# Two transformer layers with attention and gated convolutional feed-forward blocks

A Trainium2 kernel in Tile, and a series of changes to it. Each change is traced through the code, then its result is given.

The kernel carries 512 rows of a 1024-wide activation `h` through two layers, each with attention and a gated feed-forward block. `Weights` streams weight pieces from DRAM; its `high` and `low` split a piece into a high and a low part on ScalarE and VectorE, its `take` hands pieces out raw to be split by the caller, and `mm3` multiplies the parts in three TensorE passes. The down projection in `ffn` uses sums of weight blocks that the generator `down_sums` prepares: it loads a pair of row blocks, subtracts on VectorE, and stores the result to `dT[l][j]` some steps later, one step for each `next`. Many on-chip tiles come from shared tags, `t8` with 16 slots, `t4` with 10 and `t2` with 8, and Tile orders their reads, writes and slot reuse. What Python must get right is the number of `next` calls, the piece counters of `Weights`, and the number of tiles alive in each tag.

## The inputs

The reference program's inputs, by name, type and shape:

~~~text
x: float32 [1, 512, 1024]
norm_gains: float32 [2, 4, 1024]
w_qkv_a: float32 [1, 1024, 2304]
w_o_a: float32 [1, 768, 1024]
w_q_b: float32 [1, 1024, 1024]
w_o_b: float32 [1, 1024, 1024]
kv_norm: float32 [1024]
w_kvf: float32 [1024, 2064]
b_f: float32 [16]
w_up: float32 [2, 1024, 5632]
conv_w: float32 [2, 3, 5632]
conv_b: float32 [2, 5632]
w_down: float32 [2, 2816, 1024]
~~~

## The kernel

This version passes the check below. Parts that the changes do not touch are left out, as marked.

~~~python
from contextlib import ExitStack
import concourse.bass as bass
import concourse.tile as tile
from concourse import mybir
from concourse.masks import make_identity
from concourse._compat import with_exitstack
F32 = mybir.dt.float32
F32R = mybir.dt.float32r
BF16 = mybir.dt.bfloat16
AF = mybir.ActivationFunctionType
ALU = mybir.AluOpType
D = 1024
T = 512
NB = 4
KD = D // 128
HD = 64
DFF = 2816
NF = DFF // 128
EPS = 1e-6
NEG = -1e30
BIG = 3.0e38
SEVEN = range(6, 19, 2)
ND = NF // 2
LAST = 3
class Weights:
    def __init__(self, nc, new_raw, new_pair, pieces):
        self.nc, self.new_raw, self.new_pair, self.pieces = nc, new_raw, new_pair, pieces
        self.ahead, self.ahead_dma = 4, 2
        self.raw, self.ready, self.half_done = {}, {}, []
        self.n_dma = self.n_split = self.n_get = 0
    def load(self, n):
        while self.n_dma < min(n, len(self.pieces)):
# ... lines 33 to 37 left out
    def high(self):
        if self.n_split < len(self.pieces):
            self.load(self.n_split + 1 + self.ahead_dma)
            raw, pair = self.raw.pop(self.n_split), self.new_pair()
            self.nc.scalar.copy(pair[:, 0], raw)
            self.half_done.append((raw, pair))
    def low(self):
        if self.half_done:
            raw, pair = self.half_done.pop()
            self.nc.vector.tensor_tensor(pair[:, 1], raw, pair[:, 0].bitcast(F32), ALU.subtract)
            self.ready[self.n_split] = (pair[:, 0], pair[:, 1])
            self.n_split += 1
    def take(self, k):
        self.load(self.n_split + k + self.ahead_dma)
        raws = [self.raw.pop(self.n_split + i) for i in range(k)]
        self.n_split += k
        return raws
    def high_added(self):
        self.load(self.n_split + 1 + self.ahead_dma)
        raw, pair = self.raw.pop(self.n_split), self.new_pair()
        self.nc.scalar.copy(pair[:, 0], raw)
        self.nc.scalar.activation(pair[:, 1], raw, AF.Copy, scale=-1.0)
        self.nc.gpsimd.dma_start(pair[:, 1], raw, accum_op=ALU.add)
        self.ready[self.n_split] = (pair[:, 0], pair[:, 1])
        self.n_split += 1
    def split(self, n):
        while self.n_split < min(n, len(self.pieces)):
            self.high()
            self.low()
    def get(self):
        self.n_get += 1
        self.split(self.n_get + self.ahead - 1)
        return self.ready.pop(self.n_get - 1)
@with_exitstack
def trunk_kernel(ctx, tc, x, norm_gains, w_qkv_a, w_o_a, w_q_b, w_o_b, kv_norm, w_kvf, b_f,
                 w_up, conv_w, conv_b, w_down, rope, out):
    nc = tc.nc
    act, dve, pool, pe, sp = nc.scalar, nc.vector, nc.gpsimd, nc.tensor, nc.sync
    cst = ctx.enter_context(tc.tile_pool(name="cst", bufs=1))
    p8 = ctx.enter_context(tc.tile_pool(name="p8", bufs=16))
    p4 = ctx.enter_context(tc.tile_pool(name="p4", bufs=10))
    p2 = ctx.enter_context(tc.tile_pool(name="p2", bufs=8))
    sml = ctx.enter_context(tc.tile_pool(name="sml", bufs=6))
    psp = ctx.enter_context(tc.tile_pool(name="psp", bufs=8, space=bass.MemoryType.PSUM))
    def t8(shape, dt=F32, name="t8"):
        return p8.tile(shape, dt, tag="t8", name=name)
    def t4(shape, dt=F32, name="t4"):
        return p4.tile(shape, dt, tag="t4", name=name)
    def t2(shape, dt=F32, name="t2"):
        return p2.tile(shape, dt, tag="t2", name=name)
    def bank(shape, name="bank"):
        return psp.tile(shape, F32, tag="ps", name=name)
    def small(n, name):
        return sml.tile([128, n], F32, tag=name, name=name)
    xv, outv = x[0], out[0]
    def cols(w, k0, nk, c0, nc_):
        return w[k0 * 128:(k0 + nk) * 128, c0:c0 + nc_].rearrange("(k p) c -> p k c", p=128)
    wqkv = w_qkv_a[0]
    pieces = []
    def add(f):
        pieces.append(f)
    for g in range(3):
        for s in range(4):
            def f(raw, g=g, s=s):
                v = raw.rearrange("p (k c) -> p k c", k=2)
                return [(v[:, :, 0:256], cols(wqkv, 2 * s, 2, g * 256, 256)),
                        (v[:, :, 256:512], cols(wqkv, 2 * s, 2, 768 + g * 256, 256))]
# ... lines 105 to 111 left out
    def add_rows(w, chunks):
        for kc in chunks:
            add(lambda raw, kc=kc: [(raw, w[kc * 128:(kc + 1) * 128, :])])
    def add_cols(w, c):
        add(lambda raw, c=c: [(raw.rearrange("p (k c) -> p k c", k=8), cols(w, 0, 8, c, 128))])
# ... lines 117 to 128 left out
    for hf in range(2):
        for s in range(4):
            add(lambda raw, hf=hf, s=s: [(raw.rearrange("p (k c) -> p k c", k=2),
                                          cols(w_kvf, 2 * s, 2, 1024 + hf * 512, 512))])
            if hf == 1 and s == 0:
                add_cols(w_q_b[0], 0)
        if hf == 0:
# ... lines 136 to 148 left out
    W = Weights(nc, new_raw, lambda: t8([128, 2, 1024], F32R, name="w"), pieces)
    ctx.enter_context(tc.manual_schedule())
    h = cst.tile([128, NB, D], F32, name="h")
    def load_x(b):
        sp.dma_start(h[:, b, :], xv[b * 128:(b + 1) * 128, :])
    def load_gain(src, name):
        t = t4([128, D], name=name)
        sp.dma_start(t, bass.AP(tensor=src.tensor, offset=src.offset, ap=[[0, 128], [1, D]]))
        return t
    eps_t = cst.tile([128, 1], F32, name="eps_t")
    dve.memset(eps_t, EPS)
    g_row = t4([1, D], name="g_row")
    sp.dma_start(g_row, norm_gains[0:1, 0, :])
    ones = sml.tile([1, 128], F32R, tag="ones", name="ones", bufs=1)
    dve.memset(ones.bitcast(F32), 1.0)
# ... lines 164 to 166 left out
    def warm_up(n):
        for i in range(n):
            pe.matmul(warm, zero[:, 0:128], zero, start=True, stop=True)
# ... lines 170 to 175 left out
    rp = t4([128, 8, 32], name="rope")
    sp.dma_start(rp, rope)
    load_x(3)
    act.activation(sml.tile([128, 1], F32, tag="sd", name="warm"), eps_t, AF.Sqrt)
    ident = cst.tile([128, 128], F32, name="ident")
# ... lines 181 to 190 left out
    mask0 = cst.tile([128, 256], F32, name="mask0")
    mask2 = cst.tile([128, 128], F32, name="mask2")
# ... lines 193 to 197 left out
    same = cst.tile([128, 4], F32, name="same")
# ... lines 199 to 203 left out
    def mm3(o, ah, al, bh, bl, first, last, shared=False):
        pe.matmul(o, ah, bh, start=first, stop=False, skip_group_check=shared)
        pe.matmul(o, ah, bl, start=False, stop=False, skip_group_check=shared)
        pe.matmul(o, al, bh, start=False, stop=last, skip_group_check=shared)
# ... lines 208 to 217 left out
    def normed(b, r, gain):
        xn = t4([128, D], name="xn")
        for s, g in zip(H2, gain):
            dve.scalar_tensor_tensor(xn[:, s], h[:, b, s], r, g, ALU.mult, ALU.mult)
        return xn
    def by_half(gain):
        return [gain[:, s] for s in H2]
    class Mix:
        def __init__(self, gain):
            self.gain, self.st = gain, {}
        def half(self, b, n, hf, o):
            if n == 0:
                self.st[b] = (small(2, "ss"), t4([128, D], name="mix"), small(1, "sd"), small(1, "vr"))
            self.part(b, n, o, H2[hf], n == 1)
# ... lines 232 to 250 left out
    def new_xT(name):
        hi = [t8([128, 4, T], F32R, name=f"{name}h{i}") for i in range(2)]
        lo = [t8([128, 4, T], F32R, name=f"{name}l{i}") for i in range(2)]
        return hi, lo
# ... lines 255 to 263 left out
    def xs(xT, kc, s):
        return xT[0][kc // 4][:, kc % 4, s], xT[1][kc // 4][:, kc % 4, s]
    def feat_mm(w, xT, o, s):
        wh, wl = (t.rearrange("p (k c) -> p k c", k=8) for t in w)
        for kc in range(KD):
            bh, bl = xs(xT, kc, s)
            mm3(o[:, s], wh[:, kc, :], wl[:, kc, :], bh, bl, kc == 0, kc == KD - 1)
    ALL, LO, HI = slice(0, 512), slice(0, 256), slice(256, 512)
    class Proj:
        def __init__(self, KC, R, get_act):
            self.KC, self.R, self.get_act = KC, R, get_act
            self.w, self.banks, self.done = {}, {}, set()
        def weight(self, kc):
            while len(self.w) <= kc:
                self.w[len(self.w)] = W.get()
            return self.w[kc]
# ... lines 280 to 286 left out
        def both(self, kc, b):
            if (kc, b) not in self.done:
                self.done.add((kc, b))
                for hf in range(2):
                    self.step(kc, b, hf)
        def finish(self, bd, ahead, hook=None):
            n = self.KC - self.R
            if hook is None:
# ... lines 295 to 305 left out
            for b in range(NB):
                for hf in range(2):
                    for i in range(self.R):
                        if b == 0 and hf == 0:
                            W.ahead = ahead + self.R - i
                        self.step(n + i, b, hf)
                    bd.half(b, hf, hf, self.banks[b, hf])
            W.ahead = 4
    class Boundary:
        order = (0, 1, 2, 3)
        narrow = False
        def __init__(self, gain_mix, gain_next, name):
            self.mix, self.gain_next, self.name = Mix(gain_mix), gain_next, name
            self.xn, self.r = {}, {}
            self.xT = None
        def half(self, i, n, hf, o):
            b = self.order[i]
            self.mix.half(b, n, hf, o)
            if n == 0:
                if i >= 2:
                    self.transpose(self.order[i - 2])
                if i >= 1:
                    self.norm(self.order[i - 1])
            else:
                self.mix.add(b)
        def norm(self, b):
            self.r[b] = rstd_h(b)
            self.xn[b] = normed(b, self.r[b], by_half(self.gain_next))
        def transpose(self, b):
            if self.xT is None:
                self.xT = new_xT(self.name)
            transpose_in(b, self.xn.pop(b), self.xT)
    class SharedBoundary(Boundary):
        order = (2, 3, 0, 1)
        def __init__(self, gain_mix, gains, name):
            super().__init__(gain_mix, None, name)
            self.gains = gains
        def half(self, i, n, hf, o):
            b = self.order[i]
            self.mix.half(b, n, hf, o)
            if (i, n) == (3, 0):
                self.transpose(self.order[1], lambda: self.norm(self.order[2]))
            elif n == 0 and i >= 1:
                self.norm(self.order[i - 1])
            if n == 1:
                self.mix.add(b)
            if (i, n) == (2, 1):
                self.transpose(self.order[0])
        def norm(self, b):
            self.r[b] = rstd_h(b)
            self.xn[b] = xn = t4([128, D], name="xn")
            dve.tensor_scalar(xn, h[:, b, :], self.r[b], None, ALU.mult)
# ... lines 358 to 379 left out
        def second(self, xT, kc):
            n, g = self.nT[kc // 4][:, kc % 4, :], self.gains[:, 8 + kc:9 + kc]
            hi, lo = xs(xT, kc, ALL)
            act.activation(hi, n, AF.Identity, scale=g)
            dve.scalar_tensor_tensor(lo, n, g, hi.bitcast(F32), ALU.mult, ALU.subtract)
    class Final:
        order = (2, 3, 0, 1)
        narrow = True
        def __init__(self, gain_mix):
            self.mix = Mix(gain_mix)
        def out(self, b):
            self.mix.add(b, H2, lambda s: sp.dma_start(outv[b * 128:(b + 1) * 128, s], h[:, b, s]))
        def half(self, i, n, hf, o):
            self.mix.half(self.order[i], n, hf, o)
            if n:
                self.out(self.order[i])
        def part(self, b, n, o, s):
            self.mix.part(b, n, o, slice(512 + s.start, 512 + s.stop), n == 2)
            if n == 2:
                self.out(b)
# ... lines 400 to 413 left out
    def load_conv(l):
        rows = t2([44, 4, 128], name="cv_rows")
        for j in range(3):
            sp.dma_start(rows[:, j, :], conv_w[l, j].rearrange("(c p) -> c p", p=128))
        sp.dma_start(rows[:, 3, :], conv_b[l].rearrange("(c p) -> c p", p=128))
        return rows
    def conv_columns(rows):
# ... lines 421 to 423 left out
        cp = sml.tile([128, 4, 44], F32, tag="conv", name="conv", bufs=2)
        dve.tensor_copy(cp, pc)
        return cp
    def down_sums(pairs, place, queue, lag, behind):
        live, n = [], len(pairs)
        for i in range(n + lag + behind):
            if i < n:
                l, j = pairs[i]
                a, b = place()
                live.append((a, b))
                r = w_down[l][j * 256:j * 256 + 256, :].rearrange("(c p) d -> c p d", p=128)
                sp.dma_start(a, r[0])
                sp.dma_start(b[:, 0:512], r[1, :, 512:1024])
                sp.dma_start(b[:, 512:1024], r[1, :, 0:512])
            if 0 <= i - lag < n:
                a, b = live[i - lag]
                dve.tensor_tensor(a[:, 0:512], a[:, 512:1024], a[:, 0:512], ALU.subtract)
                dve.tensor_tensor(a[:, 512:1024], b[:, 0:512], a[:, 512:1024], ALU.subtract)
                dve.tensor_tensor(b[:, 0:512], b[:, 0:512], a[:, 0:512], ALU.subtract)
                dve.tensor_tensor(b[:, 512:1024], b[:, 512:1024], b[:, 0:512], ALU.subtract)
            i -= lag + behind
            if i >= 0:
                l, j = pairs[i]
                for q, t in enumerate(live[i]):
                    queue.dma_start(dT[l][j, :, q * 1024:q * 1024 + 1024], t)
            yield
    def in_one():
        t = t8([128, 2, 1024], name="dsums")
        return t[:, 0], t[:, 1]
    def in_two():
        return [t4([128, 1024], name="dsums") for _ in range(2)]
    def ffn(l, bd, cp, nxt, ahead):
# ... lines 456 to 458 left out
        def taps(c, banks, between=None):
            bb = t4([128, 2, T], name="bb")
            for s, ch in ((0, c), (1, NF + c)):
# ... lines 462 to 465 left out
                dve.scalar_tensor_tensor(bb[:, s, 2:], ps[:, :T - 2], cp[:, 0, ch:ch + 1], bb[:, s, 2:],
                                         ALU.mult, ALU.add)
                if s == 0 and between is not None:
                    between()
            return bb
# ... lines 471 to 478 left out
        def glu(c, bb):
            act.activation(bb[:, 0, :], bb[:, 0, :], AF.Gelu_apprx_tanh)
            gated.append((c, bb))
        def post(c, banks, between=None):
            product()
            glu(c, taps(c, banks, between))
        xT = None
        XA, XB = [], []
# ... lines 487 to 504 left out
        def split_pair(pair, src, n=1024):
            act.copy(pair[:, 0, :n], src)
            yield
            dve.tensor_tensor(pair[:, 1, :n], src, pair[:, 0, :n].bitcast(F32), ALU.subtract)
# ... lines 509 to 541 left out
        def weights(c):
            return seven_weights(c) if c in SEVEN else plain_weights(c)
        acts, one, two, raws, later2 = {}, {}, {}, {}, {}
        H = slice(0, 512), slice(512, 1024)
        a11, s1_, s3_, s2_ = (slice(i * 256, i * 256 + 256) for i in range(4))
        def pair_load(j):
            if j < ND:
                acts[j] = k = t8([128, 1024], name="dact")
                sp.dma_start(k[:, 0:512], hD[2 * j])
                sp.dma_start(k[:, s2_], hD[2 * j + 1, :, 256:512])
        def pair_sums(j):
            pair_load(j + 1)
# ... lines 554 to 558 left out
        def pair_highs(j):
            raws[j] = [*W.take(2), acts.pop(j)]
            one[j] = [t8([128, 2, 1024], F32R, name="w") for _ in range(3)]
            for w, r in zip(one[j], raws[j]):
                act.copy(w[:, 0], r)
        def pair_lows(j):
            for w, r in zip(one[j], raws.pop(j)):
                dve.tensor_tensor(w[:, 1], r, w[:, 0].bitcast(F32), ALU.subtract)
        def load_two(j):
            if j < ND:
                later2[j] = k, r4 = t4([128, 768], name="dact2"), t2([128, 512], name="dt4")
                sp.dma_start(k[:, 0:256], sD[j])
                sp.dma_start(k[:, 256:768], hD[2 * j + 1])
                sp.dma_start(r4, dT[l][j, :, 1536:2048])
        def pair_two(j):
            if j >= ND:
# ... lines 575 to 590 left out
        def product_of(o, a, q, w, c, bp, first=False):
            s = slice(q * 256 + bp * 128, q * 256 + bp * 128 + 128)
            mm3(o, a[0][:, s], a[1][:, s], w[0][:, c], w[1][:, c], first, False, True)
        def mul_one(j, bp):
            wa, wb, ac = [(t[:, 0], t[:, 1]) for t in one[j]]
            for key, q, w, c in (((bp, 0), 0, wa, H[0]), ((bp, 1), 3, wb, H[1]),
                                 ((bp + 2, 0), 2, wb, H[0]), ((bp + 2, 1), 1, wa, H[1])):
                if j == 0:
                    db[key] = bank([128, 512], name="acc")
                product_of(db[key], ac, q, w, c, bp, j == 0)
        def combine_one(bp):
            a, b, c, d = db[bp, 0], db[bp, 1], db[bp + 2, 0], db[bp + 2, 1]
            p1, u, u3 = (t2([128, 512], name="dsum") for _ in range(3))
            act.copy(p1, a)
            dve.tensor_tensor(u, b, p1, ALU.add)
            dve.tensor_tensor(c, c, u, ALU.add)
            act.copy(u3, c)
            dve.tensor_tensor(b, d, u, ALU.add)
            dve.tensor_tensor(d, d, u3, ALU.add)
        def p_11(j, bp):
            product_of(db[bp, 0], two[j][0], 1, two[j][1], H[0], bp)
        def p_21(j, bp):
            product_of(db[bp + 2, 0], two[j][0], 2, two[j][2], H[0], bp)
        def p_12(j, bp, part=slice(0, 512)):
            product_of(db[bp, 1][:, part], two[j][0], 0, two[j][1], slice(512 + part.start, 512 + part.stop), bp)
        def p_1(j, bp):
            p_11(j, bp)
            p_12(j, bp)
        def run(steps):
            for _ in steps:
                pass
        def down(nxt, ahead):
            pair_highs(3)
            for bp in range(2):
                for j in range(2):
                    mul_one(j, bp)
            for j in range(1, ND - 2):
                if j > 1:
                    mul_one(j, 0)
                    mul_one(j, 1)
                if j + 3 < ND:
                    pair_sums(j + 3)
                    pair_lows(j + 2)
                    pair_highs(j + 3)
                elif j + 3 == ND:
                    pair_lows(j + 2)
                    load_two(0)
            pair_two(0)
            pair_two(1)
            for bp in range(2):
                for j in (ND - 2, ND - 1):
                    mul_one(j, bp)
                combine_one(bp)
                pair_two(bp + 2)
            one.clear()
            for bp in range(2):
                for j in range(2):
                    p_21(j, bp)
                    p_1(j, bp)
            pair_two(4)
            last = range(ND - LAST, ND)
            for j in range(2, ND - 2):
                for bp in range(2):
                    p_21(j, bp)
                if 2 <= j - 2 < ND - LAST - 2:
                    p_1(j - 2, 0)
                    p_1(j - 2, 1)
                    two.pop(j - 2)
                pair_two(j + 3)
            W.n_get += 3 * ND
            for i, b in enumerate(nxt.order):
                if ahead and i < 3:
                    W.split(W.n_split + 1)
                if b >= 2:
                    nxt.half(i, 0, 1, db[b, 1])
                    for j in range(ND - 2, ND):
                        p_21(j, b - 2)
                    nxt.half(i, 1, 0, db[b, 0])
                    for bp in range(2):
                        p_1(last[0] - 2 + i, bp)
                    continue
                for j in last:
                    p_11(j, b)
                nxt.half(i, 0, 0, db[b, 0])
                if ahead and i == 3:
                    W.split(W.n_split + 1)
                parts = (slice(0, 256), slice(256, 512)) if nxt.narrow and i == NB - 1 else (slice(0, 512),)
                for q, part in enumerate(parts):
                    for j in last:
                        p_12(j, b, part)
                    if len(parts) > 1:
                        nxt.part(b, 1 + q, db[b, 1][:, part], part)
                    else:
                        nxt.half(i, 1, 1, db[b, 1])
        def half_mm(o, w, x, s, start):
            for k in range(4):
                mm3(o, w[:, 0, k, :], w[:, 1, k, :], x[0][:, k, s], x[1][:, k, s], start and k == 0, k == 3, True)
        def up(w, o, kcs):
            wh, wl = (t.rearrange("p (k c) -> p k c", k=8) for t in w)
            for kc in kcs:
                bh, bl = xs(xT, kc, ALL)
                mm3(o, wh[:, kc, :], wl[:, kc, :], bh, bl, kc == 0, kc == KD - 1)
        base = W.n_get
        first = first_products(bd, 4)
        xT = bd.xT
        post(0, first[0:2])
        post(1, first[2:4])
        W.ahead = 1
        W.split(base + 8)
        extra = sums_in()
        begun = None
        before = None
        for c in range(2, NF):
            if c == NF - 4:
                pair_load(0)
            if c == NF - 3:
                sums = down_sums([(l, ND - 2), (l, ND - 1)], in_one, pool, 1, 0)
                next(sums)
            steps = weights(c + 2) if c + 2 < NF else iter(())
            banks = [bank([128, T], name="up") for _ in range(2)]
            if c in SEVEN:
                w = halves.pop(c)
                W.n_get += 2
                x11, x21, x22 = [(xT[0][i], xT[1][i], s) for i, s in ((0, LO), (1, LO), (1, HI))]
                o1, o2, o3, o4 = banks[0][:, LO], banks[0][:, HI], banks[1][:, LO], banks[1][:, HI]
                s1, s12, s17 = (t2([128, 256], name="csum") for _ in range(3))
                def prod(o, a, x, start=False):
                    half_mm(o, w[a], x[0:2], x[2], start)
                prod(o1, "A11", x11, True)
                prod(o2, "S2", (*XB, HI))
                prod(o3, "S3", (*XA, HI), True)
                product()
                bb = taps(*before)
                act.copy(s1, o1)
                next(steps)
                dve.tensor_tensor(s12, o2, s1, ALU.add)
                dve.tensor_tensor(s17, o3, s1, ALU.add)
                glu(before[0], bb)
                prod(o1, "A12", x21)
                prod(o2, "S1", (*XA, LO))
                prod(o3, "A22", (*XB, LO))
                next(steps)
                next(steps, None)
                dve.tensor_tensor(o4, o2, s17, ALU.add)
                begun = W.get(), bank([128, T], name="up")
                up(*begun, range(4))
                prod(o2, "S4", x22)
                next(steps, None)
                dve.tensor_tensor(o3, o3, s12, ALU.add)
                next(steps, None)
                dve.tensor_tensor(o2, o2, s1, ALU.add)
            else:
                for s in range(2):
                    if s == 0 and begun:
                        w, banks[0] = begun
                        up(*begun, range(4, KD))
                        begun = None
                    else:
                        up(W.get(), banks[s], range(KD))
                    if c == NF - 2:
                        next(sums)
                    if s == 0 and before:
                        post(*before, (lambda: pair_lows(0)) if c == NF - 1 else None)
                        if c >= NF - 2:
                            pair_highs(c - NF + 2)
                            pair_sums(c - NF + 3)
                    next(steps, None)
                    next(extra, None)
            run(steps)
            before = c, banks
# ... lines 761 to 767 left out
        pool.dma_start(hD[NF - 1], hc.pop(NF - 1))
        down(nxt, ahead)
        W.ahead = 4
    st0 = sml.tile([128, 4, 8], F32, tag="st0", name="st0", bufs=1)
    st = sml.tile([128, 3, 4, 8], F32, tag="st", name="st", bufs=1)
# ... lines 773 to 775 left out
    def by_fourth(a, spec="p k (l r) -> p k r l"):
        return a.rearrange(spec, r=4)
    def reorder(*blocks):
        for i in range(2):
            for b in blocks:
                for part in range(2):
                    src = by_fourth(xT[part][i][:, :, b * 128:b * 128 + 128])
                    dst = xP[part][i].rearrange("p k (r l) -> p k r l", r=4)[:, :, :, b * 32:b * 32 + 32]
                    pool.tensor_copy(dst, src.bitcast(F32))
    def ax(g, b, kc):
        return xs(xP if g else xT, kc, slice(b * 128, b * 128 + 128))
    qks, qkT, PT, V = {}, {}, {}, {}
    def qk_post(g, b, o):
        if b == 0:
            qks[g] = t8([128, 4, 8, HD], name=f"qk{g}")
        qk = qks[g][:, b]
        act.copy(qk.rearrange("p a d -> p (a d)"), o)
        tu = t2([128, 2, 8, 16], name="tu")
        rb = 4 * min(g, 1) + b
        c2 = rp[:, rb, None, 0:16].to_broadcast([128, 8, 16])
        s_lo = rp[:, rb, None, 16:24].to_broadcast([128, 8, 8])
        s_hi = rp[:, rb, None, 24:32].to_broadcast([128, 8, 8])
        pool.tensor_tensor(tu[:, 0], qk[:, :, 0:16], c2, ALU.mult)
        pool.tensor_tensor(tu[:, 1, :, 0:8], qk[:, :, 8:16], s_lo, ALU.mult)
        pool.tensor_tensor(tu[:, 1, :, 8:16], qk[:, :, 0:8], s_hi, ALU.mult)
        pool.tensor_tensor(qk[:, :, 0:16], tu[:, 0], tu[:, 1], ALU.add)
# ... lines 802 to 809 left out
    P = {}
    def softmax(g, b, hd, s, mask, p):
        keep = st[:, g, b] if g else st0[:, b]
        dve.tensor_tensor_reduce(p, s, mask, -0.125, BIG, ALU.add, ALU.min, keep[:, hd:hd + 1])
        act.activation(p, p, AF.Exp, bias=keep[:, hd:hd + 1], scale=-1.0, accum_out=keep[:, 4 + hd:5 + hd])
    def scores(g, b):
        q = qkT[g]
        k0 = 0 if (g == 0 and b) else 1
        n = 256 if g == 0 else 128
        p = None
        for hh in range(2):
            hs_ = slice(64 * hh, 64 * hh + 64)
            o = bank([128, 2, n], name="s_ps")
            for pr in range(2):
# ... lines 824 to 826 left out
                else:
                    pe.matmul(o[:, pr, :], q[hs_, b, pr, :], q[hs_, b, 2 + pr, :], start=True, stop=True)
            if g == 0 or hh == 0:
                p = t2([128, 512 // n, n], name="p")
                P[g, b, hh] = p
# ... lines 832 to 837 left out
    def p_transpose(g, b):
        if b == 0:
            PT[g] = [t8([128, 4, 4, 128], name=f"PT{g}_{i}") for i in range(2 if g == 0 else 1)]
        for pr in range(len(PT[g])):
            p = P.pop((g, b, pr))
            o = bank([128, 4, 128], name="pT_ps")
            js = [0, 1, 2, 3] if (g or b) else [1, 3]
            pf = p.rearrange("p a c -> p (a c)")
            for j in js:
# ... lines 847 to 853 left out
    def stat_out():
        sp.dma_start(sd.rearrange("(b p) c -> p b c", p=128), st0)
    def stat_in():
        sp.dma_start(st[:, 0], sd.rearrange("(l r) c -> l r c", r=4))
    fac = {}
    def factors():
        m, l = st[:, :, :, 0:4], st[:, :, :, 4:8]
        mn = sml.tile([128, 4, 4], F32, tag="f_mn", name="f_mn", bufs=1)
        f = sml.tile([128, 3, 4, 4], F32, tag="f_f", name="f_f", bufs=1)
        w = sml.tile([128, 3, 4, 4], F32, tag="f_w", name="f_w", bufs=1)
# ... lines 864 to 895 left out
    OT = {}
    def weigh(g, pr):
        fb = bank([128, 4, 128], name="f_ps")
        for r in range(4):
            pe.transpose(fb[:, r, :], fac[g][:, r, 2 * pr:2 * pr + 2, :].rearrange("p h d -> p (h d)"), ident)
        t = ow[g, pr].rearrange("p (l r) -> p r l", r=4)
        dve.tensor_tensor(t, t, fb, ALU.mult)
    def combine(g, pr):
        t = ow.pop((g, pr))
        if pr == 0:
            OT[g] = t8([128, 2, 2, T], F32R, name=f"OT{g}")
        act.copy(OT[g][:, 0, pr, :], t)
        dve.tensor_tensor(OT[g][:, 1, pr, :], t, OT[g][:, 0, pr, :].bitcast(F32), ALU.subtract)
    def v_proj0(between):
        banks = []
        ws = [[t.rearrange("p (k c) -> p k c", k=4) for t in W.get()] for _ in range(2)]
        for b in range(4):
            if b % 2 == 0:
                banks.append(bank([128, 2, 256], name="v_ps"))
            for kc in range(KD):
                wh, wl = ws[kc // 4]
                ah, al = ax(0, b, kc)
                mm3(banks[b // 2][:, b % 2, :], ah, al, wh[:, kc % 4, :], wl[:, kc % 4, :],
                    kc == 0, kc == KD - 1)
            if b == 1:
                V[0] = t4([128, 4, 256], name="V0")
            if b % 2:
                act.copy(V[0][:, b - 1:b + 1, :], banks[b // 2])
                for f in between[b // 2]:
                    f()
    def later(f, *a):
        return lambda: f(*a)
    L = later
    W.ahead = 1
    ws, qk_banks = {}, {}
    def norm0(b):
        xn[b] = normed(b, rstd_h(b), gain0)
    def transpose0(b):
        transpose_in(b, xn.pop(b), xT)
    def qk0(b, *pieces):
        if b not in qk_banks:
            qk_banks[b] = bank([128, T], name="qk_ps")
        for s in pieces:
            if s not in ws:
                ws[s] = [t.rearrange("p (k c) -> p k c", k=2) for t in W.get()]
            wh, wl = ws[s]
            for k in range(2):
                kc = 2 * s + k
                ah, al = ax(0, b, kc)
                mm3(qk_banks[b], ah, al, wh[:, k, :], wl[:, k, :], kc == 0, kc == KD - 1)
    norm0(0)
    W.split(1)
    transpose0(0)
    W.split(2)
    qk0(0, 0)
    norm0(1)
    qk0(0, 1)
    W.split(3)
    transpose0(1)
    qk0(0, 2)
    norm0(2)
    qk0(1, 0)
    W.split(4)
    qk0(1, 1, 2)
    transpose0(2)
    qk0(0, 3)
    norm0(3)
    qk0(1, 3)
    qk_post(0, 0, qk_banks[0])
    qk_post(0, 1, qk_banks[1])
    reorder(0, 1)
    qk0(2, 0, 1)
    transpose0(3)
    qk0(2, 2, 3)
    W.split(5)
    qk_post(0, 2, qk_banks[2])
    sums = down_sums([(1, 6), (1, 7), (1, 8)], in_two, sp, 2, 2)
    next(sums)
    qk0(3, 0, 1, 2, 3)
    W.ahead = 4
    W.split(6)
    qk_post(0, 3, qk_banks[3])
    next(sums)
    reorder(2, 3)
    def wide_proj(g, name, post, between):
        banks = [bank([128, T], name=name) for _ in range(4)]
        for s in range(4):
            w = W.get()
            wh, wl = (t.rearrange("p (k c) -> p k c", k=2) for t in w)
            for b in range(4):
                for k in range(2):
                    kc = 2 * s + k
                    ah, al = ax(g, b, kc)
                    mm3(banks[b], ah, al, wh[:, k, :], wl[:, k, :], kc == 0, kc == KD - 1)
                if s == 3:
                    post(g, b, banks[b])
            for f in between[s]:
                f()
            if (g, name) != (1, "qk_ps") or s >= 1:
                next(down0, None)
    def v_post(g, b, o):
        if b == 0:
            for i in (1, 2):
                V[i] = t4([128, 4, 256], name=f"V{i}")
        act.copy(V[1][:, b, :], o[:, 0:256])
        dve.tensor_copy(V[2][:, b, :], o[:, 256:512])
    down0 = down_sums([(0, j) for j in range(9)], in_one, sp, 1, 1)
    v_proj0([[L(qk_transpose, 0, 0), L(qk_transpose, 0, 1)],
             [L(qk_transpose, 0, 2), L(qk_transpose, 0, 3), L(scores, 0, 0), L(scores, 0, 1), L(next, sums)]])
    wide_proj(1, "qk_ps", qk_post, [
        [L(p_transpose, 0, 0)],
        [L(scores, 0, 2), L(scores, 0, 3), L(p_transpose, 0, 1), L(next, sums)],
        [L(p_transpose, 0, 2), L(next, sums)],
        [stat_out, L(p_transpose, 0, 3), L(next, sums)]])
    wide_proj(2, "qk_ps", qk_post, [
        [L(qk_transpose, 1, 0), L(qk_transpose, 1, 1), L(next, sums)],
        [L(qk_transpose, 1, 2), L(scores, 1, 0), L(scores, 1, 1)],
        [L(qk_transpose, 1, 3), L(p_transpose, 1, 0)],
        [L(scores, 1, 2), L(scores, 1, 3), L(p_transpose, 1, 1), stat_in]])
    wide_proj(1, "v_ps", v_post, [
        [L(qk_transpose, 2, 0), L(qk_transpose, 2, 1), L(p_transpose, 1, 2)],
        [L(qk_transpose, 2, 2), L(qk_transpose, 2, 3), L(scores, 2, 0), L(scores, 2, 1), L(p_transpose, 1, 3)],
        [L(scores, 2, 2), L(scores, 2, 3), L(p_transpose, 2, 0)],
        [factors, L(p_transpose, 2, 1), L(p_transpose, 2, 2), L(p_transpose, 2, 3)]])
    for g in range(2):
        for pr in range(2):
            pv(g, pr)
    weigh(0, 0)
    weigh(0, 1)
    combine(0, 0)
    pv(2, 0)
    pv(2, 1)
    weigh(1, 0)
    combine(0, 1)
    weigh(1, 1)
    combine(1, 0)
    weigh(2, 0)
    combine(1, 1)
    weigh(2, 1)
    rows = load_conv(0)
    grow = t2([16, 128], name="g_rows")
    sp.dma_start(grow[0:8, :], kv_norm.rearrange("(k p) -> k p", p=128))
    sp.dma_start(grow[8:16, :], norm_gains[1, 0].rearrange("(k p) -> k p", p=128))
    gcol = sml.tile([128, 16], F32, tag="gcol", name="gcol", bufs=1)
    cp = []
    def late():
        combine(2, 0)
        combine(2, 1)
        cp.append(conv_columns(rows))
        pg = bank([128, 16], name="g_ps")
        pe.transpose(pg, grow, ident[:16, :16])
        dve.tensor_copy(gcol, pg)
    bd = Boundary(load_gain(norm_gains[0, 1], "gain01"), load_gain(norm_gains[0, 2], "gain02"), "xb")
    Proj(6, 4, lambda kc: (OT[kc // 2][:, 0, kc % 2, :], OT[kc // 2][:, 1, kc % 2, :])).finish(bd, 4, late)
    bd2 = SharedBoundary(load_gain(norm_gains[0, 3], "gain03"), gcol, "xk")
    ffn(0, bd, cp[0], bd2, 4)
    wf = t2([128, 8, 16], name="wf")
    sp.dma_start(wf, w_kvf[:, 2048:2064].rearrange("(k p) c -> p k c", p=128))
    wfh = sml.tile([128, 8, 16], F32R, tag="wfh", name="wfh", bufs=1)
    wfl = sml.tile([128, 8, 16], F32R, tag="wfl", name="wfl", bufs=1)
    dve.tensor_copy(wfh, wf)
    dve.tensor_tensor(wfl, wf, wfh.bitcast(F32), ALU.subtract)
    bfc = sml.tile([16, 1], F32, tag="bfc", name="bfc", bufs=1)
    sp.dma_start(bfc, b_f.rearrange("(p o) -> p o", o=1))
    kst = {}
    def halves(hh):
        own = slice(64 * hh, 64 * hh + 64)
        return own, slice(64 - 64 * hh, 128 - 64 * hh)
    def keys(c):
        o = bank([128, T], name="k_ps")
        feat_mm(W.get(), bd2.xT, o, ALL)
        if c % 2 == 0:
            kst[c // 2] = t8([128, 4, T], F32R, name=f"kst{c // 2}")
        ts = [kst[(2 * c + hh) // 4][:, (2 * c + hh) % 4, :] for hh in range(2)]
        for hh in range(2):
            own, _ = halves(hh)
            act.copy(ts[hh][own], o[own])
        for hh in range(2):
            own, other = halves(hh)
            dve.tensor_tensor(ts[hh][other], o[own], ts[hh][own].bitcast(F32), ALU.subtract)
    Vt = {}
    def values(banks, w, s, blocks):
        for b in blocks:
            for k in range(2):
                kc = 2 * s + k
                ah, al = xs(bd2.xT, kc, slice(b * 128, b * 128 + 128))
                mm3(banks[b], ah, al, w[0][:, k, :], w[1][:, k, :], kc == 0, kc == KD - 1)
    def value_weight():
        return [t.rearrange("p (k c) -> p k c", k=2) for t in W.get()]
    def keep_values(hf, b, o):
        if hf not in Vt:
            Vt[hf] = t8([128, 4, 512], name=f"Vt{hf}")
        (act.copy if b % 2 else dve.tensor_copy)(Vt[hf][:, b, :], o)
    down1 = down_sums([(1, j) for j in range(6)], in_two, pool, 1, 0)
    first, second = bd2.order[:2], bd2.order[2:]
    bd2.norm(second[1])
    banks = {b: bank([128, 512], name="v_ps") for b in bd2.order}
    wv = []
    W.ahead = 1
    for sp_, blocks in ((0, first), (2, first), (0, second[:1]), (2, second[:1]), (0, second[1:]), (2, second[1:])):
        if len(wv) < 4:
# ... lines 1097 to 1102 left out
        if (sp_, blocks) == (0, second[:1]):
            bd2.transpose(second[1])
            W.ahead = 3
        if len(blocks) == 1:
            W.split(min(W.n_split + 1, W.n_get + W.ahead))
        if sp_ == 2 and len(blocks) == 1:
            for bb in (first[second.index(blocks[0])], blocks[0]):
                keep_values(0, bb, banks[bb])
    del wv
    next(down1)
    cks = {}
    def load_ck(j):
        t = t4([128, 2, T], name="ck")
        s = cd[2 * j:2 * j + 2, :]
        sp.dma_start(t, bass.AP(tensor=s.tensor, offset=s.offset, ap=[[0, 128], [T, 2], [1, T]]))
        cks[j] = t
    qT = {}
# ... lines 1120 to 1179 left out
    for c in range(8):
# ... lines 1181 to 1186 left out
        if 1 <= c <= 5:
            next(gate)
        if c in (0, 1):
            next(down1)
        if c == 6:
            sp.dma_start(cd, c8)
    cqp = bank([128, 4, 16], name="cq_ps")
    for b in range(4):
        pe.transpose(cqp[:, b, :], c8[:, b * 128:(b + 1) * 128], ident[:16, :16])
    cq = sml.tile([128, 4, 16], F32, tag="cq", name="cq", bufs=1)
    dve.tensor_copy(cq, cqp)
    banks = [bank([128, 512], name="v_ps") for _ in range(4)]
    for s in range(4):
        values(banks, value_weight(), s, range(4))
        next(down1, None)
        if s == 0:
            W.ahead = 2
            q_part(0, 0)
            q_part(0, 1)
# ... lines 1206 to 1258 left out
    def f_transpose(j, i):
        p, _ = prob.pop((j, i))
        for hh in range(2):
            if i >= 2 or hh == 0:
                o = bank([128, 4, 128], name="pT_ps")
                t = t2([128, 4, 128], name="pT")
            k0 = (i + 1) * hh if i < 2 else 0
            for k in range(i + 1):
                pe.transpose(o[:, k0 + k, :], p[:, hh, k * 128:(k + 1) * 128], ident)
            if i >= 2 or hh == 1:
                act.copy(t[:, :k0 + i + 1], o[:, :k0 + i + 1])
            pT[j, i, hh] = t[:, k0:k0 + i + 1]
# ... lines 1271 to 1289 left out
    def f_out_low(j):
        o, t = ops.pop(j), OTb[j // 2]
        dve.tensor_tensor(t[:, 1, j % 2, :], o, t[:, 0, j % 2, :].bitcast(F32), ALU.subtract)
# ... lines 1293 to 1295 left out
    fill = [(kc, b) for b in range(2) for kc in range(4)]
    W.ahead, W.ahead_dma = 1, 1
    for i in range(3):
        q_part(1, i)
        if i == 0:
            W.split(W.n_get + 1)
    f_bias(0, 0)
    N = len(units)
    for n in range(N + 3):
        live = n < N
        if live:
            j, i = units[n]
            if i == 0 and j + 1 < 8:
                load_ck(j + 1)
            s = f_scores(j, i)
        if 1 <= n <= N:
            f_norm(*units[n - 1])
        if live:
# ... lines 1314 to 1316 left out
            if i == 1:
                q_low(j + 1)
            if i == 2 or (j, i) >= (6, 2):
                W.low()
            if i == 3 and j:
                f_out_low(j - 1)
            q_part(j + 1 + (i > 0), (i + 3) % 4)
        if 2 <= n < N + 2:
            f_transpose(*units[n - 2])
        if n >= N + 3 - len(fill):
            po.both(*fill[n - N - 3 + len(fill)])
        if n >= 4 and n % 2 == 0:
            for ju, iu in units[n - 4:n - 2]:
                f_pv(ju, iu)
                if iu == 3:
                    f_out_high(ju)
        if live and i == 0:
            q_high(j + 1)
        if live and (i == 1 if j < 6 else (j, i) >= (6, 1) and W.n_split < wo + 4):
            W.high()
    f_out_low(7)
    W.ahead, W.ahead_dma = 4, 2
    cp = conv_columns(load_conv(1))
    bd = Boundary(load_gain(norm_gains[1, 1], "gain11"), load_gain(norm_gains[1, 2], "gain12"), "xc")
    po.finish(bd, 4)
    ffn(1, bd, cp, Final(load_gain(norm_gains[1, 3], "gain13")), 0)
_INS = ["x", "norm_gains", "w_qkv_a", "w_o_a", "w_q_b", "w_o_b", "kv_norm", "w_kvf", "b_f",
        "w_up", "conv_w", "conv_b", "w_down"]
_OUTS = [((1, 512, 1024), "float32")]
# ... lines 1346 to 1354 left out
def kernel(**inputs):
# ... lines 1356 to 1363 left out
    for name, a in vals:
        arrays[f"in_{name}_dram"] = a
        args.append(nc.dram_tensor(f"in_{name}_dram", a.shape, _mybir.dt.from_np(a.dtype), kind="ExternalInput").ap())
    for i, (shape, dtype) in enumerate(_OUTS):
        dt = _mybir.dt.from_np(_np.dtype(dtype))
        args.append(nc.dram_tensor(f"out_{i}_dram", shape, dt, kind="ExternalOutput").ap())
# ... lines 1370 to 1374 left out
~~~

## The check

Each version is built for the chip and then run in the instruction-level simulator with its race detector on. The run must end, and the outputs must be finite and agree with the reference within bounds. A version can fail by a data race (a PSUM bank conflict among them), a semaphore race, a deadlock, NaN or inf, wrong values, a read of memory that it has not written, or a refusal by the build. The simulator fills memory that was never written with NaN and refuses most reads of bytes that still belong to an earlier tile. Tile gives a tile its slot at its first write; tiles of one tag take their slots in the order in which the code first writes them, while other ready work may be reordered; a deadlock over slots is found when the kernel is built.

## Change 1, to the kernel above

~~~diff
--- before.py
+++ after.py
@@ -672,8 +672,6 @@
                 for j in last:
                     p_11(j, b)
                 nxt.half(i, 0, 0, db[b, 0])
-                if ahead and i == 3:
-                    W.split(W.n_split + 1)
                 parts = (slice(0, 256), slice(256, 512)) if nxt.narrow and i == NB - 1 else (slice(0, 512),)
                 for q, part in enumerate(parts):
                     for j in last:
~~~

The change deletes the `W.split(W.n_split + 1)` that `down` ran at `i == 3` when `ahead` is set, so one fewer weight piece is split before `down` returns. Two things are to be checked: whether every pair that `W.get()` returns after `ffn(0, ...)` is split in piece order before its matmuls, and whether the raw and `w` tiles first written later find free slots in their tags.

`get` adds one to `n_get` and calls `self.split(self.n_get + self.ahead - 1)` before it pops `self.n_get - 1`. `split` repeats `high` and `low`, and `low` files each pair under `self.n_split` and then adds one. Every printed `W.ahead` is at least 1, so the key that is popped exists, in piece order, with its high and low parts written in the code before the `mm3` that reads them. After `ffn(0, ...)` the loop begins under `W.ahead = 1`, so the `get` that meets the unsplit piece splits just that one and the counters agree again. `ffn(1, ...)` has `ahead` 0 and never ran the deleted call.

With `ahead_dma` 2 a split has three raw tiles alive. Even if raws are `t4`, these and the two `xn` tiles of `second` take five of 10 slots. In `t8` the value loop holds four tiles of `bd2.xT`, at most two of `nT` and four pairs in `wv`, ten of 16; `Vt[0]` and up to three pairs split under `W.ahead = 3` come after the delayed piece and make at most 14. The split tiles of `down` had their last reads in `mul_one`, `p_11`, `p_12` and `p_21`, so the delayed writes wait on earlier code alone.

Verdict: it passes the check.

Result: the version passed the check.

## Change 2, to the kernel above

~~~diff
--- before.py
+++ after.py
@@ -991,15 +991,14 @@
                     post(g, b, banks[b])
             for f in between[s]:
                 f()
-            if (g, name) != (1, "qk_ps") or s >= 1:
-                next(down0, None)
+            next(down0, None)
     def v_post(g, b, o):
         if b == 0:
             for i in (1, 2):
                 V[i] = t4([128, 4, 256], name=f"V{i}")
         act.copy(V[1][:, b, :], o[:, 0:256])
         dve.tensor_copy(V[2][:, b, :], o[:, 256:512])
-    down0 = down_sums([(0, j) for j in range(9)], in_one, sp, 1, 1)
+    down0 = down_sums([(0, j) for j in range(9)], in_one, sp, 1, 2)
     v_proj0([[L(qk_transpose, 0, 0), L(qk_transpose, 0, 1)],
              [L(qk_transpose, 0, 2), L(qk_transpose, 0, 3), L(scores, 0, 0), L(scores, 0, 1), L(next, sums)]])
     wide_proj(1, "qk_ps", qk_post, [
~~~

The change advances `down0` after every piece of every `wide_proj` call, the first included, and raises its `behind` from 1 to 2. Two things are to be checked: whether each `dsums` tile, loaded earlier and held a step longer, gets a `t8` slot without waiting on later work, and whether the `next(down0, None)` calls reach the store of all nine `dT[0]` blocks.

A `dsums` tile is loaded in step i, changed in step i + 1 and stored in step i + 3. Three are held between steps, and a fourth is first written inside a step. `t8` has 16 slots, and `xT` has its last read in `v_proj0`. Counting `xP` and `qkT` as `t8`, the other printed tiles come to at most 13: four of `xP`, four `W` pairs, three of `PT[0]` and `PT[1]`, one `qks`, one `qkT`. `PT[2]` appears only after `L(qk_transpose, 2, 3)` has finished with `qks[2]`. Thirteen and three make 16. `next(down0, None)` follows the piece's last `mm3`, so one pair is then finished, and twelve and four make 16. Each first write waits on earlier code only.

`down_sums` takes `n + lag + behind` steps: 9 + 1 + 2 = 12. The three `wide_proj` calls now give four each, also 12. The last step, i = 11, stores `pairs[8]`. Blocks 0 to 8 of `dT[0]` are therefore stored before `ffn(0, ...)`, whose own generator stores 9 and 10 in its three steps.

Verdict: it passes the check.

Result: the version passed the check.

## Change 3, on top of change 2

~~~diff
--- before.py
+++ after.py
@@ -672,8 +672,6 @@
                 for j in last:
                     p_11(j, b)
                 nxt.half(i, 0, 0, db[b, 0])
-                if ahead and i == 3:
-                    W.split(W.n_split + 1)
                 parts = (slice(0, 256), slice(256, 512)) if nxt.narrow and i == NB - 1 else (slice(0, 512),)
                 for q, part in enumerate(parts):
                     for j in last:
~~~

The change removes from `down` the `W.split(W.n_split + 1)` at `i == 3`, leaving that piece to a later split, while `down0` keeps its `behind` of 2. Two things are to be checked: whether the delayed piece's `w` pair gets a `t8` slot in the new order of first writes, and whether `value_weight` and the value loop still receive each piece already split and in order.

`down0` needs 9 + 1 + 2 = 12 steps and the three `wide_proj` calls give 12, so its last `dsums` tile is stored before `ffn(0, ...)` begins and holds no `t8` slot there. Inside `down`, the `t8` tiles of `one` and `two` are last read by `mul_one`, `p_21`, `p_11` and `p_12`, all in the code before `down` returns. The delayed pair is now first written in the value loop. Alive there are four tiles of `bd2.xT`, two of `nT` if those are `t8`, and three other pairs; the delayed one makes ten of 16. Its slot depends on no later work.

`value_weight` takes its pair from `W.get()`. That call runs `self.split(self.n_get + self.ahead - 1)` first, and with `W.ahead = 1` the target is `n_get` itself. If the piece is still raw, `high` and `low` split it there, under key `n_split`, which advances by one and skips nothing. The `act.copy` and the subtraction precede the `mm3` calls in `values`, and Tile's dependencies on the pair order them. The loop thus receives whole pairs in piece order.

Verdict: it passes the check.

Result: the version passed the check.

## Change 4, to the kernel above

~~~diff
--- before.py
+++ after.py
@@ -991,7 +991,7 @@
                     post(g, b, banks[b])
             for f in between[s]:
                 f()
-            if (g, name) != (1, "qk_ps") or s >= 1:
+            if (g, name) != (1, "qk_ps") or s >= 2:
                 next(down0, None)
     def v_post(g, b, o):
         if b == 0:
~~~

The change makes `wide_proj(1, "qk_ps", ...)` skip `next(down0, None)` after its second piece as well as its first, so `down0` starts one piece later. Two things are to be checked: whether the `dsums` tiles, first written later, find `t8` slots among the attention tiles, and whether the remaining calls carry `down0` through the store of every `dT[0]` block that `ffn(0, ...)` reads.

A `dsums` tile of `down0` is loaded in step i, changed in step i + 1 and stored in step i + 2, so at most three are alive. Starting one piece later moves these steps but does not lengthen them. Counting `xP` and `qkT` as `t8`, the attention tiles and the four `W` pairs hold at most 13 of the 16 slots during the `wide_proj` calls. Thirteen and three fit.

`down_sums` has `n + lag + behind` steps, here 9 + 1 + 1 = 11, and the store of `pairs[8]` is in the step with i = 10. With `s >= 2` the first `wide_proj` call gives two steps and the other two give four each, ten in all. Step i = 9 does the subtractions for pair 8 and stores pair 7; step i = 10 never runs. The generator inside `ffn(0, ...)` covers only blocks 9 and 10.

So nothing writes `dT[0][8]`. `down` still multiplies pair 8 in `p_11`, since `last` is 8 to 10, and `load_two` fetches `dT[l][j, :, 1536:2048]` for it. Each read of that block returns memory that was never written, which the simulator fills with NaN.

Verdict: it produces NaN or inf.

Result: the version produced NaN or inf.

~~~text
NonfiniteError: dT0_75 has 65536 nan elements, 100%
~~~

## Change 5, to the kernel above

~~~diff
--- before.py
+++ after.py
@@ -975,6 +975,7 @@
     W.ahead = 4
     W.split(6)
     qk_post(0, 3, qk_banks[3])
+    sums = down_sums([(1, 6), (1, 7)], in_two, sp, 1, 3)
     next(sums)
     reorder(2, 3)
     def wide_proj(g, name, post, between):
~~~

The change rebinds `sums`, after one step of the first generator, to a new `down_sums` over `(1, 6)` and `(1, 7)` with `lag` 1 and `behind` 3. Two things are to be checked: whether every `dT[1]` block that `ffn(1, ...)` loads is stored by some generator, and whether the `dsums` tiles of both generators leave enough `t4` slots for the tiles written after them.

The only printed store into `dT` is the last part of a `down_sums` step. The first generator, over `(1, 6)`, `(1, 7)` and `(1, 8)` with `lag` 2 and `behind` 2, stores nothing before i = 4. It receives one `next`, which only loads pair `(1, 6)`, and then its name is bound to the new generator. Each `L(next, sums)` is built after that and holds the new one. The new generator has 2 + 1 + 3 = 6 steps and gets six: one at once, one in `v_proj0`, three in the first `wide_proj` and one in the second. It stores blocks 6 and 7. `down1` stores 0 to 5, and the generator in `ffn(1, ...)` stores 9 and 10.

Block 8 of `dT[1]` has no writer. `down` uses pair 8 in `p_11` through `last`, and `load_two` reads `dT[l][j, :, 1536:2048]`, so unwritten memory is read.

The `t4` slots are not what breaks: two pairs hold four `dsums` tiles where three pairs held six, and the abandoned two are accessed by nothing after their loads.

Verdict: it produces NaN or inf.

Result: the version produced NaN or inf.

~~~text
NonfiniteError: dT1_76 has 65536 nan elements, 100%
~~~
